# Reworked split of the odd output rows of result 44 between the Pool and SP queues, with a new head order and recomputed rows

A Trainium2 kernel in Tile, reviewed for correctness before it was run.

## The reference

~~~python
import numpy as np
def setup_inputs():
    batch, n_heads, seq_t, seq_s, channels = 8, 12, 512, 512, 64
    return {
        "x": np.random.randn(batch, n_heads, seq_t, channels).astype(np.float32),
        "y": np.random.randn(batch, n_heads, seq_s, channels).astype(np.float32),
    }
def reference(x: np.ndarray, y: np.ndarray) -> np.ndarray:
    return np.einsum('bhtc,bhsc->bhts', x, y).astype(np.float32)
import numpy as _np_drawn
_drawn = setup_inputs
def setup_inputs():
    _np_drawn.random.seed(105514959)
    return _drawn()
~~~

## The kernel before

This version passed the check below.

~~~python
from contextlib import ExitStack
import concourse.bass as bass
import concourse.tile as tile
from concourse import bass_utils, mybir
from concourse._compat import with_exitstack
@with_exitstack
def kernel_body(
    ctx: ExitStack,
    tc: tile.TileContext,
    x: bass.AP,
    y: bass.AP,
    out: bass.AP,
):
    nc = tc.nc
    B, H, T, C = x.shape
    _, _, S, _ = y.shape
    P = 128
    G = 16
    Q = P // G
    R = T // Q
    NG = B * H // G
    NH = 2 * NG
    V = G // 4
    K = 8
    E = R // K
    D = 32
    SLOTS = 5
    N = K * S
    SINGLE = 2 * V - 2
    ALONE = [2, 3, 4, 5]
    SHARED = V * NH - V
    PAIRS = 4
    LATE = 10
    ROUND = [1, 2, 0]
    ROUNDS = [ROUND[n % 3] for n in range(LATE)]
    while len(ROUNDS) < (V * NH - SINGLE) // 2:
        ROUNDS += [PAIRS - 1, *ROUND[LATE % 3:], *ROUND[:LATE % 3]]
    LAST = 2 * ROUNDS[(V * NH - SINGLE) // 2 - 1]
    CUT = [S, 3 * S]
    LEFT = 2 * S
    fp32 = mybir.dt.float32
    bf16 = mybir.dt.bfloat16
    u32 = mybir.dt.uint32
    COPY = mybir.ActivationFunctionType.Copy
    assert C == 2 * D and S == T and R == 2 * D and Q * V == D
    assert N == R * C and NG > 2
    xf, yf, of = (a.rearrange("b h t c -> (b h t c)") for a in (x, y, out))
    xv, yv = (a.rearrange("(g p n) -> g p n", p=P, n=N) for a in (xf, yf))
    ov = of.rearrange("(o u h q n) -> o h q u n", u=2, h=V, q=Q * E, n=N)
    ow = of.rearrange("(o a j q n) -> o j q a n", a=4, j=2, q=Q * E, n=N)
    def buffer(name, width, dtype):
        return nc.alloc_sbuf_tensor(name, [P, width], dtype)[:, :]
    room = buffer("room", 2 * PAIRS * N, fp32)
    pairs = [room[:, 2 * n * N:2 * (n + 1) * N] for n in range(PAIRS)]
    slots = [p[:, j * N:(j + 1) * N] for p in pairs for j in range(2)]
    def spare(g, lo, hi):
        return slots[SLOTS + g - 1][:, lo * N // 4:hi * N // 4]
    spares = range(1, 2 * PAIRS - SLOTS + 1)
    xks = [
        spare(g, 0, 2).bitcast(bf16) if g in spares else buffer(f"xk{g}", R * C, bf16)
        for g in range(NG - 1)
    ]
    ybs = [
        [
            spare(g, 2 + h, 3 + h).bitcast(u32) if g in spares else buffer(f"yb{h}{g}", R // 2 * D, u32)
            for g in range(NG - 1 + h)
        ]
        for h in range(2)
    ]
    xbs = [buffer(f"xb{half}", K * E * D, u32) for half in range(2)]
    xTs = [buffer(f"xT{i}", K * D * E, u32) for i in range(2)]
    yTs = [buffer(f"yT{i}", D * R // 2, u32) for i in range(2)]
    pms = [nc.alloc_psum_tensor(f"pm{i}", [P, 4, S], fp32)[:, :, :] for i in range(2)]
    turns = [(0, 5), (5, 3), (8, 8)]
    engines = {"act": nc.scalar, "dve": nc.vector, "pool": nc.gpsimd, "pe": nc.tensor, "sp": nc.sync}
    sems, ticks, snaps, writer, readers = {}, {}, {}, {}, {}
    known, own = {e: {} for e in engines}, {e: {} for e in engines}
    def need(name, points, told=True):
        best = {}
        for p, v in points:
            if known[name].get(p, 0) < v:
                best[p] = max(best.get(p, 0), v)
        for p, v in list(best.items()):
            if any(snaps[q, w].get(p, 0) >= v for q, w in best.items() if q != p):
                del best[p]
        for p, v in best.items():
            if told:
                engines[name].wait_ge(sems[p], v)
            known[name][p] = v
            for q, w in snaps[p, v].items():
                known[name][q] = max(known[name].get(q, 0), w)
    def promise(name, reads, writes):
        points = [writer[r] for r in (*reads, *writes) if r in writer]
        points += [v for w in writes for v in readers.get(w, ())]
        if name == "pool" and name in ticks:
            points.append((name, ticks[name]))
        return points
    def record(name, p, step, reads, writes, queue=False):
        at = (p, ticks.get(p, 0) + step)
        ticks[p] = at[1]
        if not queue:
            own[name][p] = at[1]
        snaps[at] = {**known[name], **own[name], p: at[1]}
        for r in reads:
            readers.setdefault(r, []).append(at)
        for w in writes:
            writer[w], readers[w] = at, []
    def signal(p):
        if p not in sems:
            sems[p] = nc.alloc_semaphore(p)
        return sems[p]
    def emit(name, make, reads=(), writes=(), dma=None, by=None, step=1):
        need(name, promise(name, reads, writes))
        p = by or name
        if dma is not None:
            p, step = f"dma{dma}", 16
        made = make().then_inc(signal(p), step)
        record(name, p, step, reads, writes, dma is not None)
        return made.ins.name
    late = [f"dma{LAST}", "dmapool"]
    for p in late:
        signal(p)
    loaded = {}
    places = [0, 4, 3, 1, 2, 0, 4, 3, 1, 2, 4, 3]
    first = [0, 1, 2, 4, 0, 1]
    heads = [0, 2, 1, 3]
    held = {
        SLOTS + g - 1: [[("xk", g)], [("yb", h, g, ch) for h in range(2) for ch in range(2)]]
        for g in spares
    }
    in_front = ["dve", "pool", "dve", "act"]
    def copy(name, dst, src, reads, writes, by=None):
        emit(
            name,
            lambda: nc.scalar.activation(dst, src, COPY)
            if name == "act"
            else engines[name].tensor_copy(dst, src),
            reads,
            writes,
            by=by,
        )
    def both(*ids):
        return [("slot", i, pm) for i in ids for pm in range(2)]
    def place(ap, pattern):
        name = ap.tensor.name
        return mybir.PhysicalAccessPattern(
            ap=pattern, offset=ap.offset, dtype=ap.dtype, memref=name, memsetref=f"{name}_set"
        )
    def transfer(name, dst, src, to=None, of=None):
        to = to or dst.ap
        of = of or [src.ap[0], *[[1, 1]] * (len(to) - len(src.ap)), *src.ap[1:]]
        return engines[name].add_instruction(
            mybir.InstDMACopy(
                name=nc.get_next_instruction_name(),
                engine=engines[name].engine,
                ins=[place(src, of)],
                outs=[place(dst, to)],
                mode="Copy",
                cce_op=mybir.AluOpType.bypass,
                queue={"sp": "qSPDynamicHW", "pool": "qPoolDynamic"}[name],
            )
        )
    def load(n):
        i = loaded[n] = places[n]
        return emit(
            "sp",
            lambda: nc.sync.dma_start(slots[i], (yv if n % 2 else xv)[n // 2]),
            writes=both(i),
            dma=i,
        )
    def compress(n):
        i = loaded.pop(n)
        g = n // 2
        if n % 2 == 0:
            xk = g % (NG - 1)
            copy("act", xks[xk], slots[i], both(i), [("xk", xk)])
            return
        ys = slots[i].rearrange("p (r c) -> p r c", c=C)
        for half in range(2):
            b = g % (NG - 1 + half)
            yv2 = ybs[half][b].bitcast(bf16).rearrange("p (j c w) -> p j w c", j=R // 2, w=2)
            for ch in range(2):
                copy(
                    in_front[2 * half + ch] if n < 2 * NG - 1 or ch == 0 else "pool",
                    yv2[ch * 64:(ch + 1) * 64],
                    ys[half * 64:(half + 1) * 64, :, ch * D:(ch + 1) * D].rearrange(
                        "p (j w) c -> p j w c", w=2
                    ),
                    both(i),
                    [("yb", half, b, ch)],
                )
    def mix(i, name, part):
        g, half = divmod(i, 2)
        ch, u = divmod(part, 2)
        lo = half * 64 + u * D
        xk = g % (NG - 1)
        xv2 = xbs[half].bitcast(bf16).rearrange("p (k e c u) -> p k e c u", k=K, e=E, u=2)
        copy(
            name,
            xv2[part * D:(part + 1) * D, :, :, :, u],
            xks[xk].rearrange("p (e k c) -> p k e c", e=E, k=K)[lo:lo + D, :, :, ch * D:(ch + 1) * D],
            [("xk", xk)],
            [("xb", half, part)],
        )
    def transposes(i):
        g, half = divmod(i, 2)
        b = g % (NG - 1 + half)
        emit(
            "dve",
            lambda: nc.vector.transpose(
                xTs[half].rearrange("p (k r e) -> p k e r", k=K, e=E),
                xbs[half].rearrange("p (k e c) -> p k e c", k=K, e=E),
            ),
            [("xb", half, part) for part in range(4)],
            [("xT", half)],
        )
        emit(
            "dve",
            lambda: nc.vector.transpose(
                yTs[half].rearrange("p (r j) -> p j r", r=D),
                ybs[half][b].rearrange("p (j c) -> p j c", c=D),
            ),
            [("yb", half, b, ch) for ch in range(2)],
            [("yT", half)],
            by="made",
            step=V,
        )
    def products(half, h, k):
        xT = xTs[half].bitcast(bf16).rearrange("p (k h m) -> p k h m", k=K, h=V)
        yT = yTs[half].bitcast(bf16)
        for j in range(4):
            last = nc.tensor.matmul(
                pms[k // 4][:, j, :], xT[:, k + j, h, :], yT[:, h * S:(h + 1) * S],
                start=True, stop=True,
            )
        return last
    def all_products():
        with nc.Fori(1, V * NH + 1, 2 * V, engines=[nc.tensor.engine]) as first:
            for half in range(2):
                for j, h in enumerate(heads):
                    at = half * V + j
                    if j == 0:
                        nc.tensor.wait_ge(sems["made"], first + (half * V + V - 1))
                    for p in range(2):
                        nc.tensor.wait_ge(sems[f"free{p}"], first + at)
                        products(half, h, 4 * p).then_inc(signal("pe"), 1)
    def part(name, dst, src, k, reads, dma):
        assert src.ap[0][1] == 2 * k and dst.ap[0][1] == k
        emit(
            name, lambda: transfer(name, dst, src, dst.ap),
            reads=reads, dma=dma,
        )
    def shares(o, s):
        to, mine = ov[o // V, heads[o % V]], slots[s]
        def odd(name, b, e, k, lo, hi):
            p = 4 * e + 32 * b + (32 if e > 7 else 0)
            n = 2 * k
            dst = to[p // 2:p // 2 + n, 1, lo:hi].rearrange("(k i) n -> k i n", i=2)
            part(name, dst, mine[p + 1:p + 2 * n:2, lo:hi], k, both(s), "pool" if name == "pool" else s)
        for b in range(2):
            for e, k in turns:
                odd("pool", b, e, k, 0, N if e else CUT[b])
        for b in range(2):
            odd("sp", b, 0, 4, CUT[b], N - b * LEFT)
    remade = [
        (1, CUT[1], (N - LEFT - CUT[1]) // 3, 4, 13, 3, 0),
        (1, N - LEFT, LEFT, 20, 8, 5, 0),
        (0, CUT[0], (N - CUT[0]) // 8, 4, 0, 8, 0),
    ]
    def lies(e):
        return 4 * e + (32 if e > 7 else 0)
    def again():
        half, h = SHARED // V % 2, heads[SHARED % V]
        xT = xTs[half].bitcast(bf16)
        yT = yTs[half].bitcast(bf16)
        for b, first, width, n, e, k, skip in remade:
            for q in range(4 * k // n - 1, -1, -1):
                begin, end = first + q * width, first + (q + 1) * width
                cuts = sorted({begin, end, *range(begin + (S - skip) % S, end, S), *(c for c in range(0, N, S) if begin < c < end)})
                top = lies(e) + (q + 1) * n
                for lo, hi in zip(cuts, cuts[1:]):
                    stop = (lo // S * V + h) * P + 32 * b + 20
                    at = lo - begin + skip
                    assert at // S == (hi - begin + skip - 1) // S
                    last = nc.tensor.matmul(
                        pms[0][:top, at // S, at % S:at % S + hi - lo],
                        xT[:, stop - top:stop],
                        yT[:, h * S + lo % S:h * S + lo % S + hi - lo], start=True, stop=True,
                    )
        return last
    def rest():
        half = SHARED // V % 2
        to = ov[SHARED // V, heads[SHARED % V]]
        top = lies(16)
        mine = xks[0][:top].bitcast(fp32)[:, :LEFT]
        emit("pe", again, [("xT", half), ("yT", half)], [("pm", 0)])
        copy("dve", mine, pms[0][:top, :LEFT // S].rearrange("p j s -> p (j s)"), [("pm", 0)], [("xk", 0)])
        for b, first, width, n, e, k, skip in sorted(remade, key=lambda r: r[4]):
            row, pieces = 16 * b + 10 - n // 2, 4 * k // n
            dst = to[row:row + n // 2, 1, first:first + pieces * width]
            dst = dst.rearrange("i (k n) -> k i n", k=k) if n == 4 else dst.rearrange("(k i) n -> k i n", k=k)
            p = lies(e)
            part("pool", dst, mine[p + 1:p + 4 * k:2, skip:skip + width], k, [("xk", 0)], "pool")
    def store(o):
        i, j = divmod(o, V)
        if o == SHARED:
            s = 2 * ROUNDS[(o - SINGLE) // 2]
            shares(o, s)
        elif o == SHARED + 1:
            n = ROUNDS[(o - SINGLE) // 2]
            emit(
                "sp", lambda: transfer("sp", ow[i, heads[j - 1]][:, :2], pairs[n][::2]),
                reads=both(2 * n, 2 * n + 1), dma=2 * n,
            )
            emit(
                "sp", lambda: transfer("sp", ov[i, heads[j]][:, 1], slots[2 * n + 1][1::2]),
                reads=both(2 * n + 1), dma=2 * n + 1,
            )
        elif o in ALONE:
            s = first[o]
            emit("sp", lambda: nc.sync.dma_start(ov[i, heads[j]], slots[s]), reads=both(s), dma=s)
        elif o % 2:
            n = first[o] // 2 if o < SINGLE else ROUNDS[(o - SINGLE) // 2]
            emit(
                "sp", lambda: transfer("sp", ow[i, heads[j - 1]], pairs[n]),
                reads=both(2 * n, 2 * n + 1), dma=2 * n,
            )
    def result(o):
        s = first[o] if o < SINGLE else 2 * ROUNDS[(o - SINGLE) // 2] + o % 2
        ot = slots[s].rearrange("p (r s) -> p r s", s=S)
        for k in range(0, K, 4):
            pm = k // 4
            half = o // V % 2
            reads, writes = [("xT", half), ("yT", half)], [("pm", pm)]
            signal("pe")
            need("pe", promise("pe", reads, writes), told=False)
            record("pe", "pe", 1, reads, writes)
            copy(
                "dve" if o == V * NH - 1 else "act", ot[:, k:k + 4, :], pms[pm],
                [("pm", pm)], [("slot", s, pm), *(held[s][pm] if s in held else ())], by=f"free{pm}",
            )
        store(o)
    def prepare(i):
        if i < NH:
            transposes(i)
        if i + 1 < NH:
            for part in range(4):
                mix(i + 1, "dve", part)
    for n in range(SLOTS):
        tc.no_tile_sem_insts.add(load(n))
    tc.close()
    tc.compile()
    for p in range(2):
        nc.scalar.nop().then_inc(signal(f"free{p}"), 1)
        ticks[f"free{p}"] = 1
    for half, name in enumerate(("dve", "pool")):
        emit(
            name,
            lambda: engines[name].memset(xbs[half], 0.0),
            writes=[("xb", half, part) for part in range(4)],
        )
    for n in range(2 * NG):
        if n > 7:
            result(n - 8)
        compress(n)
        mix(n // 4, "pool", n % 4)
        if n == 4:
            transposes(0)
        if n < 5:
            load(n + SLOTS)
        elif n in (6, 8):
            load(n // 2 + 7)
        if n == 9:
            transposes(1)
    prepare(2)
    for o in range(V, V * NH):
        result(o)
        if o % V == V - 1:
            prepare(o // V + 2)
    all_products()
    rest()
    emit("sp", nc.sync.nop)
    for points in ([p for p in sems if p not in late], late):
        need("pool", [(p, ticks[p]) for p in points])
        numbers = [sems[p].num for p in points]
        assert max(numbers) - min(numbers) == len(points) - 1
        nc.gpsimd.sem_clear(range(min(numbers), max(numbers) + 1))
_INS = ['x', 'y']
_OUTS = [((8, 12, 512, 512), 'float32')]
def kernel(**inputs):
    import numpy as _np
    import concourse.bacc as _bacc
    import concourse.tile as _tile
    from concourse import mybir as _mybir
    from concourse.bass_utils import run_bass_kernel_spmd as _run
    nc = _bacc.Bacc("TRN2", target_bir_lowering=False, num_devices=1)
    arrays, args = {}, []
    for name in _INS:
        a = _np.ascontiguousarray(inputs[name])
        if a.dtype.kind in "iu":
            a = a.astype(_np.int64)
        arrays[f"in_{name}_dram"] = a
        args.append(nc.dram_tensor(f"in_{name}_dram", a.shape, _mybir.dt.from_np(a.dtype), kind="ExternalInput").ap())
    for i, (shape, dtype) in enumerate(_OUTS):
        dt = _mybir.dt.from_np(_np.dtype(dtype))
        args.append(nc.dram_tensor(f"out_{i}_dram", shape, dt, kind="ExternalOutput").ap())
    with _tile.TileContext(nc) as tc:
        kernel_body(tc, *args)
    r = _run(nc, [arrays], core_ids=[0])
    got = tuple(r.results[0][f"out_{i}_dram"] for i in range(len(_OUTS)))
    return got[0]
~~~

## The change

The odd rows of the shared result no longer go out partly on the Pool queue in column slices. SP stores the first eight odd rows of each of two blocks at full width. PE recomputes the two odd rows left over in each block, and they are stored from a small SBUF copy. A small SBUF-to-SBUF transfer into `passed` takes the place of each dropped Pool store. The head order becomes `[1, 3, 0, 2]`, so the recomputation always has enough stationary columns in front of it.

~~~diff
--- before.py
+++ after.py
@@ -35,10 +35,8 @@
     ROUNDS = [ROUND[n % 3] for n in range(LATE)]
     while len(ROUNDS) < (V * NH - SINGLE) // 2:
         ROUNDS += [PAIRS - 1, *ROUND[LATE % 3:], *ROUND[:LATE % 3]]
     LAST = 2 * ROUNDS[(V * NH - SINGLE) // 2 - 1]
-    CUT = [S, 3 * S]
-    LEFT = 2 * S
     fp32 = mybir.dt.float32
     bf16 = mybir.dt.bfloat16
     u32 = mybir.dt.uint32
     COPY = mybir.ActivationFunctionType.Copy
@@ -70,8 +68,9 @@
     xbs = [buffer(f"xb{half}", K * E * D, u32) for half in range(2)]
     xTs = [buffer(f"xT{i}", K * D * E, u32) for i in range(2)]
     yTs = [buffer(f"yT{i}", D * R // 2, u32) for i in range(2)]
     pms = [nc.alloc_psum_tensor(f"pm{i}", [P, 4, S], fp32)[:, :, :] for i in range(2)]
+    passed = buffer("passed", 16, u32)
     turns = [(0, 5), (5, 3), (8, 8)]
     engines = {"act": nc.scalar, "dve": nc.vector, "pool": nc.gpsimd, "pe": nc.tensor, "sp": nc.sync}
     sems, ticks, snaps, writer, readers = {}, {}, {}, {}, {}
     known, own = {e: {} for e in engines}, {e: {} for e in engines}
@@ -122,9 +121,9 @@
         signal(p)
     loaded = {}
     places = [0, 4, 3, 1, 2, 0, 4, 3, 1, 2, 4, 3]
     first = [0, 1, 2, 4, 0, 1]
-    heads = [0, 2, 1, 3]
+    heads = [1, 3, 0, 2]
     held = {
         SLOTS + g - 1: [[("xk", g)], [("yb", h, g, ch) for h in range(2) for ch in range(2)]]
         for g in spares
     }
@@ -251,23 +250,25 @@
             reads=reads, dma=dma,
         )
     def shares(o, s):
         to, mine = ov[o // V, heads[o % V]], slots[s]
-        def odd(name, b, e, k, lo, hi):
+        def odd(name, b, e, k, hi=N):
             p = 4 * e + 32 * b + (32 if e > 7 else 0)
             n = 2 * k
-            dst = to[p // 2:p // 2 + n, 1, lo:hi].rearrange("(k i) n -> k i n", i=2)
-            part(name, dst, mine[p + 1:p + 2 * n:2, lo:hi], k, both(s), "pool" if name == "pool" else s)
+            dst = to[p // 2:p // 2 + n, 1, :hi].rearrange("(k i) n -> k i n", i=2)
+            part(name, dst, mine[p + 1:p + 2 * n:2, :hi], k, both(s), "pool" if name == "pool" else s)
         for b in range(2):
             for e, k in turns:
-                odd("pool", b, e, k, 0, N if e else CUT[b])
+                if e:
+                    odd("pool", b, e, k)
+                else:
+                    emit(
+                        "pool", lambda: transfer("pool", passed[:2 * k], xbs[0][:2 * k, :16]),
+                        [("xb", 0, 0)], ["passed"], "pool",
+                    )
         for b in range(2):
-            odd("sp", b, 0, 4, CUT[b], N - b * LEFT)
-    remade = [
-        (1, CUT[1], (N - LEFT - CUT[1]) // 3, 4, 13, 3, 0),
-        (1, N - LEFT, LEFT, 20, 8, 5, 0),
-        (0, CUT[0], (N - CUT[0]) // 8, 4, 0, 8, 0),
-    ]
+            odd("sp", b, 0, 4)
+    remade = [(1, 0, N // 8, 4, 8, 8, 0), (0, 0, N // 8, 4, 0, 8, 0)]
     def lies(e):
         return 4 * e + (32 if e > 7 else 0)
     def again():
         half, h = SHARED // V % 2, heads[SHARED % V]
@@ -291,11 +292,11 @@
     def rest():
         half = SHARED // V % 2
         to = ov[SHARED // V, heads[SHARED % V]]
         top = lies(16)
-        mine = xks[0][:top].bitcast(fp32)[:, :LEFT]
+        mine = xks[0][:top].bitcast(fp32)[:, :S]
         emit("pe", again, [("xT", half), ("yT", half)], [("pm", 0)])
-        copy("dve", mine, pms[0][:top, :LEFT // S].rearrange("p j s -> p (j s)"), [("pm", 0)], [("xk", 0)])
+        copy("dve", mine, pms[0][:top, :1].rearrange("p j s -> p (j s)"), [("pm", 0)], [("xk", 0)])
         for b, first, width, n, e, k, skip in sorted(remade, key=lambda r: r[4]):
             row, pieces = 16 * b + 10 - n // 2, 4 * k // n
             dst = to[row:row + n // 2, 1, first:first + pieces * width]
             dst = dst.rearrange("i (k n) -> k i n", k=k) if n == 4 else dst.rearrange("(k i) n -> k i n", k=k)
~~~

## The check

The check is the build for the chip, then a run in the instruction-level simulator with its race detector on. The run must end, and the outputs must be finite and agree with the reference within bounds. The ways it can end:

A. it passes
B. a data race: two accesses to the same memory (SBUF, PSUM or DRAM) that nothing orders, a PSUM bank conflict among them
C. a semaphore race: a wait that different increments can meet, or an increment or clear that is not ordered with a wait and can change what the wait sees
D. deadlock or hang: instructions wait on each other for ever, whether the build finds the cycle, the simulator stops, or the run times out
E. NaN or inf turns up in an output or on the way
F. wrong values: finite, but they differ from the reference by more than the check allows
G. a read of memory that was never written or still holds another tile's data, or an access out of bounds
H. the build refuses the kernel: no space, an operand or instruction that the hardware rules do not allow, or a check of the builder such as low-precision accumulation
I. the chip stops the program with an error

## The review, before the run

Constants: N=4096, S=512, V=4, NH=12, SHARED=44. `ROUNDS[19]` is 2, so result 44 lies in slot 4 and result 45 in slot 5. Results 46 and 47 use slots 0 and 1, so slots 4 and 5 are not rewritten afterwards.

**The Pool DMA semaphore (least trust).** `shares` now emits six Pool DMAs, all on `dmapool`:
- b=0: `passed` (tick 16), `odd` e=5 (32), `odd` e=8 (48).
- b=1: `passed` (64), `odd` e=5 (80), `odd` e=8 (96).

Both `passed` transfers declare `["passed"]` as a write. At the second, `promise` returns `writer["passed"]`, which is `("dmapool", 16)`. `record` does not put queue ticks into `own`, and Pool has never waited on `dmapool`, so `need` emits `wait_ge(dmapool, 16)`.

By then two more DMAs have been issued on that semaphore, each adding 16. Neither store waits for the first `passed`; they wait for slot 4 through `free0`/`free1`. Any of the three can therefore bring the semaphore to 16. The Trainium skill's DMA page says that DMAs on one queue do not complete in order, and that two in flight on one semaphore can satisfy a wait meant for the first.

In the likely timeline the first `passed` finishes early, since it depends only on `mix(10)`. That is timing, not an order.

The old code never did this. Its Pool DMAs only read `both(s)` or `("xk", 0)`, so `dmapool` was waited on only at its final total. Per-slot semaphores with an intermediate wait have one DMA in flight. The three stores on `dma4` at the end are waited on only at their total.

**`passed` contents.** The source `xbs[0][:10, :16]` is fully written by the memset, then by `mix`. Its last writer is `mix(10)`, emitted in `prepare(9)` at o=31. The read waits on that DVE tick and nothing rewrites the bytes. `passed` is never read. If the wait at 16 does not order the two writes, they also form a write-write race behind the semaphore fault.

**Coverage of odd rows, q = 0..63.**
- SP, p=32b: q 0–7 and 16–23.
- Pool e=5: 10–15 and 26–31.
- Pool e=8: 32–47 and 48–63.
- `remade`, `row = 16*b + 8`: 8–9 and 24–25.

Every row is written exactly once. The `part` assertions hold: 8 against 4 for SP, 16 against 8 for the remade pieces.

**Recomputation.** Width is 512, `skip` is 0, and each piece is one matmul into bank 0. `top` runs 96, 92, …, 68 and then 32, …, 4, so each smaller write leaves the previous four partitions intact. With `heads[0] = 1`, the smallest start for b=1 is 128+52−68 = 112, so no slice goes negative. With head 0 it would have been −16, which explains the new order. The copy reads `[96, 512]`, all written, into `xk0`, which holds 2048 fp32 per partition. `again` waits for the last `free0` reader of `pm` 0.

**Head order elsewhere.** Paired stores use `ow[i, heads[j-1]]`. j=1 gives index 1 (heads 1 and 3); j=3 gives index 0 (heads 0 and 2). The order of the two slots matches. `all_products` uses the same list. Result 45 writes the even rows of heads 1 and 3 and the odd rows of head 3, as needed.

**Space and build.** The buffers total 208,896 bytes per partition. `passed` adds 64, under about 208 KiB. No use of `CUT` or `LEFT` remains. The DMA dtypes match, so there is no cast.

**Hang.** Nothing that Pool waits for depends on Pool's later work. `dmapool` ends at 8·16 = 128, which is the value finally waited on.

**Numerics.** The bf16 operands and fp32 accumulation are unchanged.

What remains open is whether the detector treats completions on one Pool queue as ordered. The code and the DMA rules both argue against it.

A 29%, B 6%, C 57%, D 1%, E 1%, F 2%, G 1%, H 2%, I 1%

Forecast: C

## The result

The version failed with a semaphore race.

~~~text
SemaphoreRace: Pool (I-552) waits for semaphore $101 dmapool >= 16, which can be met by Pool (I-547) (incremented it to 16) and also by Pool (I-550) (incremented it to 48): on hardware the wait may pass after either.
~~~

## The repair

A later version passed the same check. Against the failing version:

~~~diff
--- before.py
+++ after.py
@@ -69,7 +69,7 @@
     xTs = [buffer(f"xT{i}", K * D * E, u32) for i in range(2)]
     yTs = [buffer(f"yT{i}", D * R // 2, u32) for i in range(2)]
     pms = [nc.alloc_psum_tensor(f"pm{i}", [P, 4, S], fp32)[:, :, :] for i in range(2)]
-    passed = buffer("passed", 16, u32)
+    passed = buffer("passed", 2 * 16, u32)
     turns = [(0, 5), (5, 3), (8, 8)]
     engines = {"act": nc.scalar, "dve": nc.vector, "pool": nc.gpsimd, "pe": nc.tensor, "sp": nc.sync}
     sems, ticks, snaps, writer, readers = {}, {}, {}, {}, {}
@@ -262,8 +262,8 @@
                     odd("pool", b, e, k)
                 else:
                     emit(
-                        "pool", lambda: transfer("pool", passed[:2 * k], xbs[0][:2 * k, :16]),
-                        [("xb", 0, 0)], ["passed"], "pool",
+                        "pool", lambda: transfer("pool", passed[:2 * k, 16 * b:16 * (b + 1)], xbs[0][:2 * k, :16]),
+                        [("xb", 0, 0)], [("passed", b)], "pool",
                     )
         for b in range(2):
             odd("sp", b, 0, 4)
~~~

## Which parts matter

Each of these was run through the same check:

- only the part of the repair at lines 265 to 266 (from `"pool", lambda: transfer("pool", passed[:2 * k], xbs[0][:2 * k, :16]),`) of the failing version: was refused by the build ("IndexError: slice (Some(16), Some(32), None) for dimension 1 is out of range [0, 16] for [128, 16] /   line 309, in store: shares(o, s) /   line 264, in shares: emit(")

## Why

The fault is in the new branch of `shares`. For each of the two values of `b` it issues a Pool transfer with the arguments `[("xb", 0, 0)], ["passed"], "pool",`. Both transfers write the same slice of `passed`, declare the same resource name and count on the same semaphore, `dmapool`.

Counted in code order, the first transfer takes `dmapool` to 16. The two `odd("pool", b, e, k)` stores for e=5 and e=8 take it to 32 and 48. Then comes the second `passed` transfer. `promise` looks up `writer["passed"]` and finds `("dmapool", 16)`.

`need` cannot drop that point. Pool has not waited on `dmapool` before, so `known["pool"]` holds no count for it, and no snapshot of the other points holds one either. It therefore emits a wait for `dmapool >= 16`.

The wait is meant to say that the first `passed` transfer has landed. By then two more DMAs that add to the same counter have been issued, and neither store waits for the first transfer. A value of 16 does not say which DMA supplied it.

The message matches this count. The waiter, I-552, fits the second `passed` transfer, in front of which `need` put the wait. I-547, at 16, is the first `passed` transfer, and I-550, at 48, is the third DMA, the e=8 store.

In the kernel before, Pool DMAs declared only reads. Their semaphore was waited on only at its total, in the loop at the end of the kernel, so no partial count had to name one DMA.

The repair has three edits:
- `[("passed", b)]` gives each transfer its own name. `promise` finds no earlier writer, so the wait at 16 is never emitted. This is what removes the reported fault.
- `passed[:2 * k, 16 * b:16 * (b + 1)]` gives each transfer its own 16 columns. No order between the two is then needed, so this is a cure. Renaming alone would have dropped the wait while two unordered writes still hit the same bytes (not run).
- `passed = buffer("passed", 2 * 16, u32)` makes room for the second slice. The run of lines 265 to 266 without it was refused by the build, with columns 16 to 32 out of range for `[128, 16]`. Widening alone would leave the shared name and so the wait (not run).

The new head order, the `remade` table, the full-width SP stores and the removal of `CUT` and `LEFT` are unchanged in the passing version. They have nothing to do with the fault.

The evidence does not show what the check would say of the rename alone. Nor does it show why the message names the increment to 48 and not the one to 32.

## On a chip

The early wait is possible on a chip: the Trainium skill's DMA page says that DMAs on one queue need not finish in order and that two in flight on one semaphore can fill a wait meant for the first. By the code it should not harm the output here, because both transfers copy the same unchanged bytes of `xbs[0]` and `passed` is never read. No chip run is shown.

## The review in hindsight

The review was right. The deciding step was to follow the repeated `["passed"]` write through `promise`, `record` and `need` to `wait_ge(dmapool, 16)`, and then to count that two more DMAs had been issued on `dmapool` before that wait. Comparing with the earlier code, which never waited on `dmapool` below its total, confirmed that the change had introduced the hazard.

One detail is looser than the tool's report. "Any of the three can therefore bring the semaphore to 16" holds as reasoning, but the message names only the first transfer and the one that reached 48.

The review did note that `passed` is never read and that nothing rewrites the source bytes. It could have gone on to say that the dependency itself was therefore needless, which points straight at separate slices as the repair.

## What to carry to other kernels

When several DMAs count on one semaphore, check each wait against the total of all the DMAs that can have been issued on it by the time the wait runs; a wait at a lower count may be met by a later DMA than the one it is meant for. When a change adds a DMA that writes a scratch buffer, check whether a second write to the same bytes makes the dependency tracker emit such a partial wait. If the order is not needed, give each transfer its own bytes and its own tracked name together, and enlarge the buffer to hold them.
